# A change to a kernel

A Trainium2 kernel in raw Bass. Each change is traced through the code before it is run; then its result is given, and at the end why.

## The inputs

From the reference program:

~~~python
D_MODEL = 1024
BATCH = 1
SEQ = 1024
DEPTH = 2
DEC_BATCH = 1
DEC_SEQ = 32
PAST_LEN = 256
CHUNK = 64
N_MIXERS = 2
N_GDN_LAYERS = (DEPTH + 1) // 2
N_MLSTM_LAYERS = DEPTH // 2
GDN_HEADS = 8
GDN_DK = 128
GDN_DV = 128
GDN_KW = GDN_HEADS * GDN_DK
GDN_VW = GDN_HEADS * GDN_DV
GDN_QKV = 2 * GDN_KW + GDN_VW
GDN_IN = GDN_QKV + GDN_VW + 2 * GDN_HEADS
CONV_W = 4
DT_MIN = 1e-3
DT_MAX = 0.1
ML_HEADS = 8
ML_DK = 64
ML_DV = 128
ML_KW = ML_HEADS * ML_DK
ML_VW = ML_HEADS * ML_DV
ML_IN = 2 * ML_KW + 2 * ML_VW + 2 * ML_HEADS
FFN_HIDDEN = ((-(-8 * D_MODEL // 3)) + 255) // 256 * 256
RMS_EPS = 1e-6
L2_EPS = 1e-6
NEG = -1e30
kernel_name = "hybrid_gdn_mlstm_streaming_step"
_drawn_inputs = setup_inputs
def setup_inputs(seed: int = 0) -> dict:
    key = jax.random.key(seed)
    ks = jax.random.split(key, 24)
    f32 = jnp.float32
    NG, NM = N_GDN_LAYERS, N_MLSTM_LAYERS
    def nrm(k, shape, s):
        return s * jax.random.normal(k, shape, f32)
    dt = jnp.exp(jax.random.uniform(ks[10], (NG, GDN_HEADS), f32, math.log(DT_MIN), math.log(DT_MAX)))
    return {
        "x_prompt": nrm(ks[0], (BATCH, SEQ, D_MODEL), 1.0),
        "x_sample": nrm(ks[1], (DEC_BATCH, DEC_SEQ, D_MODEL), 1.0),
        "state_gdn_conv": nrm(ks[2], (NG, DEC_BATCH, CONV_W - 1, GDN_QKV), 1.0),
        "state_gdn_S": nrm(ks[3], (NG, DEC_BATCH, GDN_HEADS, GDN_DK, GDN_DV), 0.1),
        "state_mlstm_C": nrm(ks[4], (NM, DEC_BATCH, ML_HEADS, ML_DK, ML_DV), 0.3),
        "state_mlstm_n": nrm(ks[5], (NM, DEC_BATCH, ML_HEADS, ML_DK), 0.3),
        "state_mlstm_m": nrm(ks[6], (NM, DEC_BATCH, ML_HEADS), 1.0),
        "norm_mix": 1.0 + nrm(ks[7], (DEPTH, D_MODEL), 0.01),
        "gdn_w_in": nrm(ks[8], (NG, D_MODEL, GDN_IN), D_MODEL ** -0.5),
        "gdn_conv_w": nrm(ks[9], (NG, CONV_W, GDN_QKV), CONV_W ** -0.5),
        "gdn_a_log": jnp.log(jax.random.uniform(ks[11], (NG, GDN_HEADS), f32, 1.0, 16.0)),
        "gdn_dt_bias": dt + jnp.log(-jnp.expm1(-dt)),
        "gdn_norm": 1.0 + nrm(ks[12], (NG, GDN_DV), 0.01),
        "gdn_w_out": nrm(ks[13], (NG, GDN_VW, D_MODEL), GDN_VW ** -0.5),
        "ml_w_in": nrm(ks[14], (NM, D_MODEL, ML_IN), D_MODEL ** -0.5),
        "ml_b_i": nrm(ks[15], (NM, ML_HEADS), 0.1),
        "ml_b_f": 3.0 + nrm(ks[16], (NM, ML_HEADS), 0.5),
        "ml_norm": 1.0 + nrm(ks[17], (NM, ML_VW), 0.01),
        "ml_w_out": nrm(ks[18], (NM, ML_VW, D_MODEL), ML_VW ** -0.5),
        "norm_ffn": 1.0 + nrm(ks[19], (DEPTH, D_MODEL), 0.01),
        "ffn_w_gu": nrm(ks[20], (DEPTH, D_MODEL, 2 * FFN_HIDDEN), D_MODEL ** -0.5),
        "ffn_w_down": nrm(ks[21], (DEPTH, FFN_HIDDEN, D_MODEL), FFN_HIDDEN ** -0.5),
        "norm_final": 1.0 + nrm(ks[22], (D_MODEL,), 0.01),
    }
def setup_inputs(seed=0):
    import zlib
    import numpy as np
    out = dict(_drawn_inputs(seed))
    spreads = {}
    factors = {'gdn_norm': 5.902, 'ml_norm': 8.0, 'norm_ffn': 4.747, 'norm_final': 5.652}
    for name, (base, spread) in spreads.items():
        noise = np.random.default_rng([zlib.crc32(name.encode()), seed]).standard_normal(out[name].shape)
        drawn = base * np.exp(spread * noise) if base else spread * noise
        out[name] = __import__('jax').numpy.asarray(drawn.astype(out[name].dtype))
    for name, factor in factors.items():
        out[name] = (out[name] * factor).astype(out[name].dtype)
    return out
~~~

## The kernel

This version passes the check below. Parts that the changes do not touch are left out, as marked.

~~~python
import math
from contextlib import ExitStack
import concourse.bass as bass
from concourse import mybir
ALU = mybir.AluOpType
ACT = mybir.ActivationFunctionType
AX = mybir.AxisListType
F32 = mybir.dt.float32
F32R = mybir.dt.float32r
BF16 = mybir.dt.bfloat16
P = 128
PROMPT = 1024
SAMPLE = 32
TOK = PROMPT + SAMPLE
D = 1024
KB = D // P
NU = 3
UNIT = TOK // NU
HEADS = 8
DK, DV = 128, 128
MDK = 64
FFN = 2816
FB = FFN // P
TILES = 9
BATCHES = 3
HIST = 3
TAPS = 4
GCOL = PROMPT + HIST
CW = GCOL + SAMPLE
# ... lines 30 to 35 stand in the diff
def tile_cols(c):
    start = c * P if c < TILES - 1 else GCOL
    return slice(start, start + P)
def unit_cols(n):
    return slice(n * UNIT, (n + 1) * UNIT)
def semaphores(nc, ctx, tag, again=False):
    made = []
    def sem(name):
        if again:
            made.append(nc.alloc_semaphore(name=f"{tag}_{name}"))
            return made[-1]
        return ctx.enter_context(nc.semaphore(f"{tag}_{name}"))
# ... lines 48 to 53 left out
def split_product(pe, out, w_hi, w_lo, rhs_hi, rhs_lo, first, last):
    pe.matmul(out, w_hi, rhs_hi, start=first, stop=False)
    pe.matmul(out, w_hi, rhs_lo, start=False, stop=False)
    return pe.matmul(out, w_lo, rhs_hi, start=False, stop=last)
class Trunk:
    pass
# ... lines 60 to 89 stand in the diff
            op = nc.gpsimd.tensor_tensor(lo, st, hi.bitcast(F32), ALU.subtract)
        if 1 in halves:
# ... lines 92 to 97 stand in the diff
    def __init__(self, nc, tk, sem, buf, gain, slots, r):
        self.nc, self.tk, self.gain, self.slots, self.r = nc, tk, gain, slots, r
        self.g = buf("g", [P, KB], F32)
        self.g_in = sem("gain_landed")
        self.sq_done, self.ss_done, self.ln_done, self.r_done = sem("sq_done"), sem("ss_done"), sem("ln_done"), sem("r_done")
        self.h_done, self.hi_done = sem("h_done"), sem("hi_done")
        self.lo_done, self.pool_lo_done = sem("lo_done"), sem("pool_lo_done")
    def slot(self, n):
# ... lines 106 to 120 left out
        nc, tk, r = self.nc, self.tk, self.r
# ... lines 122 to 134 left out
        def high(n):
            for i, half in enumerate(self.HALVES):
                act.wait_ge(self.h_done, 2 * n + i + 1)
                nc.scalar.copy(tk.hi[:, half, unit_cols(n)], self.slot(n)[:, half]).then_inc(self.hi_done, 1)
# ... lines 139 to 151 left out
        nc, tk = self.nc, self.tk
        def low(n):
            dve.wait_ge(self.hi_done, 2 * n + 2)
            cols, mine = unit_cols(n), slice(self.BY_POOL, KB)
            nc.vector.tensor_tensor(tk.lo[:, mine, cols], self.slot(n)[:, mine],
                                    tk.hi[:, mine, cols].bitcast(F32), ALU.subtract).then_inc(self.lo_done, 1)
# ... lines 158 to 173 left out
        cols, mine = unit_cols(n), slice(0, self.BY_POOL)
# ... lines 175 to 178 left out
        sem = semaphores(nc, ctx, tag)
        buf = lambda s, *a: ctx.enter_context(nc.sbuf_tensor(f"{tag}_{s}", *a))
# ... lines 181 to 204 left out
    ps, x = tk.ps, tk.x
    with ExitStack() as ctx:
        sem = semaphores(nc, ctx, "load")
        buf = lambda s, *a: ctx.enter_context(nc.sbuf_tensor(f"load_{s}", *a))
        rows = buf("rows", [P, 3, D], F32)
        landed = [sem(f"rows_landed{s}") for s in range(3)]
# ... lines 211 to 271 left out
def store_phase(nc, tk, gain, y_prompt, y_sample):
    ps, x = tk.ps, tk.x
    H = KB // 2
    with ExitStack() as ctx:
        sem = semaphores(nc, ctx, "store")
        buf = lambda s, *a: ctx.enter_context(nc.sbuf_tensor(f"store_{s}", *a))
# ... lines 278 to 281 left out
        g_in, sq_done, ss_done, ln_done, r_done, y_done = (
            sem("gain_landed"), sem("sq_done"), sem("ss_done"), sem("ln_done"), sem("r_done"), sem("y_done"))
# ... lines 284 to 358 left out
def out_ffn_phase(nc, tk, w_out, gain, w_gu, w_down, tag):
    TURN = FB // 2
    B = 6
    U = 4 * NU + NU * KB
    H = KB // 2
    ps, x = tk.ps, tk.x
# ... lines 365 to 371 stand in the diff
        def load(sp, t):
            for b in range(4):
                ws.load(sp, t * B + (KB + b), b % 2, gu[:, :, bass.ds(t * (2 * P) + (b // 2 * P + b % 2 * FFN), P)])
# ... lines 375 to 381 stand in the diff
        silu, hid = work[:, 0:NU], work[:, NU:2 * NU]
# ... lines 383 to 390 stand in the diff
                                                        sem("ln_done"), sem("r_done"))
        unit_done = sem("unit_done")
        gate_done, silu_done, silu_r_done = sem("gate_done"), sem("silu_done"), sem("silu_r_done")
        hid_done, hi_done, lo_done = sem("hid_done"), sem("hid_hi_done"), sem("hid_lo_done")
        added = sem("added")
        DOWN = (6, 7, 1, 2)
        block = ctx.enter_context(nc.Block())
# ... lines 398 to 409 stand in the diff
                load(sp, t)
        @block.gpsimd
        def _(pool):
            ws.start(pool)
            pool.sem_inc(unit_done, U)
            pool.sem_inc(gate_done, NU)
# ... lines 416 to 423 stand in the diff
            with pool.Fori(1, TURN) as t:
                for b in range(B):
                    pool.wait_ge(unit_done, t * U + (NU * (b + 1) if b < 4 else U))
                    split(pool, t, b)
        @block.tensor
        def _(pe):
            def out_tile(n, m):
                i = n * KB + m
                if n == 0:
                    ws.wait_ready(pe, m)
# ... lines 434 to 440 stand in the diff
                pe.wait_ge(sq_summed, 2 * n + 2)
# ... lines 442 to 446 left out
            def turn(t, first):
                for b in range(4):
                    ws.wait_ready(pe, t * B + (KB + b))
                    for n in range(NU):
# ... lines 451 to 454 left out
                        if b == 0 and n >= 1:
# ... lines 456 to 462 stand in the diff
                    if first and b == 0:
                        sums(2)
                ws.wait_ready(pe, t * B + (KB + 5))
                for n in range(NU):
                    pe.wait_ge(hi_done, t * 6 + (NU + n + 1))
                    pe.wait_ge(lo_done, t * 6 + (2 * NU + n + 1))
                    for m in range(KB):
                        if first and n == 0 and m < 2:
                            pe.wait_ge(ln_done, NU)
# ... lines 472 to 482 stand in the diff
                        sums(n - 1)
# ... lines 484 to 487 left out
        def _(act):
# ... lines 489 to 499 left out
            def root(n):
                act.wait_ge(ss_done, n + 1)
                nc.scalar.activation(r[:, n], ps[:, 6 + n % 2, 0:UNIT], ACT.Ln, bias=tk.eps[:, 0:1],
                                     scale=1.0 / D).then_inc(ln_done, 1)
                act.wait_ge(ln_done, n + 1)
# ... lines 505 to 512 stand in the diff
            with act.Fori(0, TURN) as t:
                for j in range(2):
# ... lines 515 to 517 left out
                    for n in range(NU):
                        act.wait_ge(hid_done, t * 6 + (j * NU + NU + n + 1))
                        act.wait_ge(unit_done, t * U + U)
                        nc.scalar.copy(hid_hi[:, j, n], hid[:, n]).then_inc(hi_done, 1)
# ... lines 522 to 528 stand in the diff
            def split_low(n, m):
                dve.wait_ge(x_hi_done, n * KB + m + 1)
                nc.vector.scalar_tensor_tensor(out=tk.lo[:, m, unit_cols(n)], in0=x[:, m, unit_cols(n)],
                                               scalar=g[:, m:m + 1], in1=tk.hi[:, m, unit_cols(n)].bitcast(F32),
                                               op0=ALU.mult, op1=ALU.subtract).then_inc(x_lo_done, 1)
            def sum_blocks(n, h):
                dve.wait_ge(sq_done, 2 * n + h + 1)
                if n:
# ... lines 537 to 546 stand in the diff
                    out_add(n, m)
# ... lines 548 to 580 left out
def gdn_phase(nc, tk, a):
    ps = tk.ps
    B = 4
    U = B * NU
    w_in = a["gdn_w_in"][0].rearrange("(k p) f -> p k f", p=P)
# ... lines 586 to 597 left out
    O_SQUARES = ((), (0,), (1,), (2,), (), (), ())
# ... lines 599 to 604 stand in the diff
        buf = lambda s, *a: ctx.enter_context(nc.sbuf_tensor(f"gdn_{s}", *a))
        ws = WeightStream(nc, tk, ctx, sem, "gdn", 2)
# ... lines 607 to 609 left out
        tails = buf("tails", [P, 2, HIST * 3, HEADS], F32)
        tail_rows = buf("tail_rows", [P, 2, P], F32)
        R = HIST * 3 * HEADS
        tails_turned, tails_copied, tails_out = sem("tails_turned"), sem("tails_copied"), sem("tails_out")
# ... lines 614 to 637 left out
        def load(sp, t, ahead, b):
            ws.load(sp, t * B + (ahead * B + b), b % 2, w_in[:, :, bass.ds(t * P + (ahead * P + b * D), P)])
        pro = gdn_prologue(nc, tk, sem, buf, a, w_in, ws, gates, conv_w, hist, gain, raw, qkv, tail_rows,
                           conv[0:2 * HEADS].rearrange("p a c -> p (a c)"))
        unit_done, evacuated = sem("unit_done"), sem("evacuated")
        conv_steps, conv_done, silu_done, z_silu_done = (sem("conv_steps"), sem("conv_done"), sem("silu_done"),
                                                         sem("z_silu_done"))
        taps_taken, frames_taken, cols_taken = sem("taps_taken"), sem("frames_taken"), sem("cols_taken")
        sq_done, ss_done, ln_done, rs_done, unit_len = (sem("sq_done"), sem("ss_done"), sem("ln_done"),
                                                        sem("rs_done"), sem("unit_len_done"))
        osq_done, oss_done, oln_done, ors_done = sem("osq_done"), sem("oss_done"), sem("oln_done"), sem("ors_done")
# ... lines 649 to 653 left out
        chain, y_done, vn_done, o_done, s_done = (sem("chain"), sem("y_done"), sem("vn_done"), sem("o_done"),
# ... lines 655 to 660 stand in the diff
            def weights(t, ahead, b):
                load(sp, t, ahead, b)
# ... lines 663 to 669 left out
            def head(t, ahead):
                for b in range(1, B) if ahead >= 1 else ():
                    weights(t, 1, b)
                if ahead == 2:
                    weights(t, 2, 0)
                store(t)
                if ahead >= 1:
                    sp.wait_ge(s_out, t * 32 + 64)
                    sp.sem_inc(ws.checked, 1)
                    states(t + 1)
# ... lines 680 to 682 left out
            for b in range(1, B):
                weights(0, 0, b)
            states(0)
            weights(0, 1, 0)
# ... lines 687 to 698 stand in the diff
            pool.sem_inc(evacuated, 2)
            pool.sem_inc(s_out, 32)
            def weights(t, ahead, b, halves):
                if 0 in halves and (b >= 2 or ahead >= 1):
                    pool.wait_ge(unit_done, t * U + (ahead * U + NU * (b - 1)))
                ws.split(pool, t * B + (ahead * B + b), b % 2, t * 32 + (ahead * 32 + b // 2 * 16 + 16), b % 2, halves)
# ... lines 705 to 712 left out
            def head(t, ahead):
                for r in range(BATCHES):
                    for l in range(LEVELS):
                        mask(t, r, l)
                        for first, k, b in ((2, 1, 1), (LEVELS + 1, 1, 2), (2 * LEVELS, 1, 3), (2 * LEVELS + 4, 2, 0)):
# ... lines 718 to 723 stand in the diff
                weights(0, 0, b, (0, 1))
            weights(0, 1, 0, (0, 1))
# ... lines 726 to 730 left out
        def _(pe):
            def piece(t, n, only_third=None):
                u, k = n // KB, n % KB
                b, cols = u // NU, unit_cols(u % NU)
                if n % (NU * KB) == 0:
# ... lines 736 to 742 stand in the diff
# ... lines 743 to 871 left out
# ... lines 872 to 884 stand in the diff
                act.wait_ge(unit_done, t * U + (u + 1))
                b, n = u // NU, u % NU
                src = ps[:, u % 2, 0:UNIT]
# ... lines 888 to 974 left out
            def head(t, more, past):
# ... lines 976 to 984 left out
                for r in range(BATCHES + 1):
                    if r < BATCHES:
                        prepare(t, r, pieces)
                    for l in range(LEVELS):
# ... lines 989 to 998 left out
                        for u in O_ROOTS[l] if r == 0 and past else ():
# ... lines 1000 to 1005 stand in the diff
                            nc.scalar.preload_act_table_set("natural_log_exp_and_others")
                        if more and (r, l) == (2, 4):
# ... lines 1008 to 1035 left out
            with act.Fori(1, HEADS - 1) as t:
                head(t, True, True)
            head(HEADS - 1, False, True)
            for n in range(NU):
# ... lines 1040 to 1045 stand in the diff
                return nc.vector.tensor_scalar(dst, src, 1.0, None, ALU.mult)
# ... lines 1047 to 1051 left out
            def convolve(h, ch, tap):
                src, slot = raw[:, ch % 2], ch % 2
# ... lines 1054 to 1146 left out
            def head(t, more, past):
                for r in range(BATCHES + 1):
                    if r < BATCHES:
                        prepare(t, r)
                    for l in range(LEVELS):
                        if r > 0 and 2 * l < 9:
                            chain_step(t, r - 1, 2 * l)
                        if r < BATCHES:
                            join(t, r, l)
                        for u in O_FINISH[l] if r == 0 and past else ():
                            finish(t - 1, u)
                        if r > 0 and 2 * l + 1 < 9:
                            chain_step(t, r - 1, 2 * l + 1)
                        if (r, l) == (0, 2):
                            dve.wait_ge(s_out, t * 32 + 32)
                            nc.vector.memset(state[:, 0], 0.0).then_inc(s_init, 1)
                            if more:
                                take_taps(t + 1)
                        if more and (r, l) in taps:
                            if (r, l) == (2, 1):
                                dve.wait_ge(prep_done, t * 15 + 15)
                            convolve(t + 1, *taps[r, l])
                        if more and r == BATCHES:
                            for i in SCALED[l]:
                                if i == 3:
                                    dve.wait_ge(chain, t * 27 + 25)
                                scale(t + 1, i)
                if more:
                    dve.wait_ge(tok_done, t * 6 + 6)
                    take_columns(t + 1)
# ... lines 1177 to 1183 left out
                scale(0, i)
# ... lines 1185 to 1196 stand in the diff
    ab = buf("p_ab", [P, TILES, 2 * HEADS], F32)
# ... lines 1198 to 1200 left out
    small_in, w_landed = sem("p_small_in"), sem("p_w_landed")
    zeroed, w_hi, w_split = sem("p_zeroed"), sem("p_w_hi"), sem("p_w_split")
    turned, copied, ab_done, ab_copied = sem("p_turned"), sem("p_copied"), sem("p_ab_done"), sem("p_ab_copied")
# ... lines 1204 to 1210 stand in the diff
        sp.dma_start(rate[:], a["gdn_a_log"].to_broadcast([P, H])).then_inc(small_in, 16)
# ... lines 1212 to 1226 stand in the diff
        nc.gpsimd.memset(ab_t[:, TOK:TILES * P], -80.0).then_inc(zeroed, 1)
    def tensor(pe):
# ... lines 1229 to 1235 stand in the diff
        pe.transpose(ps[:, 7, 0:R], rows[0:R, 0], tk.ident[0:R, 0:R]).then_inc(turned, 1)
        pe.transpose(ps[:, 7, R:R + RH], rows[0:RH, 1], tk.ident[0:RH, 0:RH]).then_inc(turned, 1)
        pe.wait_ge(ab_copied, NU)
        pe.wait_ge(zeroed, 5)
# ... lines 1240 to 1310 left out
def mlstm_phase(nc, tk, a):
    ps = tk.ps
# ... lines 1313 to 1318 stand in the diff
    with ExitStack() as ctx:
        sem = semaphores(nc, ctx, "ml", again=True)
        buf = lambda s, *sh: ctx.enter_context(nc.sbuf_tensor(f"ml_{s}", *sh))
        ws = WeightStream(nc, tk, ctx, sem, "ml", 3, stages=3)
# ... lines 1323 to 1341 left out
        def load(sp, t, ahead, b):
# ... lines 1343 to 1349 stand in the diff
                ws.load(sp, t * B + (ahead * B + b), b, w_in[:, :, bass.ds(t * P + start, P)])
        full_rows = (qkv[MDK:P, 0:2, 0:TOK], qs[MDK:P], kw[:, :, :, MDK:P], state[MDK:P])
        pro = mlstm_prologue(nc, tk, sem, buf, a, w_in, ws, gates, gain, m_end, qkv, v_tok, num[0:2 * HEADS], full_rows)
        unit_done, evacuated = sem("unit_done"), sem("evacuated")
# ... lines 1354 to 1358 left out
        sq_done, ss_done, v_done, ln_done, rs_done = (sem("sq_done"), sem("ss_done"), sem("v_done"), sem("ln_done"),
# ... lines 1360 to 1365 stand in the diff
            def weights(t, ahead, b):
                load(sp, t, ahead, b)
            def states(t):
                sp.dma_start(state[0:MDK, 1, 0:DV], a["state_mlstm_C"][0, 0, t]).then_inc(s_in, 16)
                sp.dma_start(state[0:MDK, 1, DV:DV + 1], a["state_mlstm_n"][0, 0, t][:, None]).then_inc(s_in, 16)
# ... lines 1371 to 1376 left out
            def head(t, ahead):
                for b in range(1, B) if ahead >= 1 else ():
                    weights(t, 1, b)
                if ahead == 2:
                    weights(t, 2, 0)
                store(t)
                if ahead >= 1:
                    sp.wait_ge(s_out, t * 64 + 128)
                    sp.sem_inc(ws.checked, 1)
                    states(t + 1)
# ... lines 1387 to 1390 left out
            weights(0, 0, 2)
            states(0)
            weights(0, 1, 0)
# ... lines 1394 to 1405 stand in the diff
            pool.sem_inc(evacuated, 2)
            pool.sem_inc(s_out, 64)
            def weights(t, ahead, b):
                if ahead >= 1:
                    pool.wait_ge(unit_done, t * U + ((ahead - 1) * U + NU * (b + 1)))
                dmas = 32 if b == 0 else 16
                ws.split(pool, t * B + (ahead * B + b), b, t * dmas + (ahead * dmas + dmas), b)
# ... lines 1413 to 1416 left out
            weights(0, 1, 0)
            with pool.Fori(0, HEADS - 2) as t:
                for ahead, b in ((1, 1), (1, 2), (2, 0)):
# ... lines 1420 to 1425 stand in the diff
                u, third = n // 3, n % 3
                b, cols = u // NU, unit_cols(u % NU)
                if n % 9 == 0:
                    ws.wait_ready(pe, t * B + b)
# ... lines 1430 to 1436 stand in the diff
            def rows_of(bank, q, r):
# ... lines 1438 to 1494 left out
            def head(t, more):
                n = 0
                def pieces(count):
                    nonlocal n
                    for _ in range(count if more else 0):
                        piece(t + 1, n)
                        n += 1
                pe.wait_ge(cols_done, t + 1)
                pe.wait_ge(taken, t * 3 + 3)
                for r in range(BATCHES + 1):
                    if r < BATCHES:
                        prepare(t, r, pieces)
                    for i in range(BATCHES):
                        pieces(FILL[r] // BATCHES + (i < FILL[r] % BATCHES))
                        if r > 0:
                            chunk(t, r - 1, i)
                for u in range(NU):
                    pieces(2)
                    sums(t, u)
# ... lines 1514 to 1522 left out
        def _(act):
# ... lines 1524 to 1574 left out
            def head(t, more):
# ... lines 1576 to 1583 left out
                for r in range(BATCHES + 1):
                    if r < BATCHES:
                        prepare(t, r, pieces)
                    for i in range(BATCHES):
# ... lines 1588 to 1593 stand in the diff
                            nc.scalar.preload_act_table_set("natural_log_exp_and_others")
# ... lines 1595 to 1612 left out
                evacuate(0, u, True)
# ... lines 1614 to 1619 stand in the diff
                return nc.vector.tensor_scalar(dst, src, 1.0, None, ALU.mult)
# ... lines 1621 to 1662 left out
            def head(t, more):
# ... lines 1664 to 1690 left out
                for n in range(NU):
# ... lines 1692 to 1698 left out
                    nc.vector.tensor_tensor(dst, dst, cols, ALU.mult).then_inc(final_done, 1)
# ... lines 1700 to 1702 left out
                take_raw(0, j)
# ... lines 1704 to 1709 stand in the diff
    R = TILES * H
# ... lines 1711 to 1717 left out
    small_in, w_landed = sem("p_small_in"), sem("p_w_landed")
    zeroed, w_hi, w_split = sem("p_zeroed"), sem("p_w_hi"), sem("p_w_split")
# ... lines 1720 to 1741 stand in the diff
        nc.gpsimd.memset(v_tok[:, :, :, DV:DV + 1], 1.0).then_inc(zeroed, 1)
        for i, rest in enumerate(full_rows):
            pool.wait_ge(zeroed, 5 + i)
            nc.gpsimd.memset(rest, 0.0).then_inc(zeroed, 1)
        pool.wait_ge(zeroed, 5 + len(full_rows))
    def tensor(pe):
# ... lines 1748 to 1754 stand in the diff
        pe.wait_ge(zeroed, 5)
# ... lines 1756 to 1788 left out
        over = lambda t: t[:][:, None, :].to_broadcast([P, TILES, H])
# ... lines 1790 to 1832 left out
def build_trunk(nc, a):
    with ExitStack() as ctx:
        buf = lambda s, *sh: ctx.enter_context(nc.sbuf_tensor(s, *sh))
        tk = Trunk()
        tk.ps = ctx.enter_context(nc.psum_tensor("ps", [P, 8, 512], F32))
        tk.x_dram = nc.dram_tensor("x_kept", (P, KB, TOK), F32).ap()
        tk.ones, tk.ident, tk.upto = buf("ones", [P, P], F32), buf("ident", [P, P], F32), buf("upto", [P, P], F32)
# ... lines 1840 to 1845 stand in the diff
# ... lines 1846 to 1874 left out
~~~

## The check

Each version is built for the chip and then run in the instruction-level simulator with its race detector on. The run must end, and the outputs must be finite and agree with the reference within bounds. A version can fail by a data race, a semaphore race, a deadlock, NaN or inf, wrong values, a read of memory that it has not written, or a refusal by the build. The simulator fills memory that was never written with NaN and refuses most reads of bytes that still belong to an earlier tile.

## Change 1, to the kernel above

~~~diff
--- before.py
+++ after.py
@@ -30,6 +30,7 @@
 CPAD = GCOL + P
 CU = CW // NU
 LEVELS = 7
+KEPT = 2
 RMS_EPS = 1e-6
 L2_EPS = 1e-6
 NEG = -1e30
@@ -60,30 +61,36 @@
 class Parts:
     pass
 class WeightStream:
-    def __init__(self, nc, tk, ctx, sem, name, ring, stages=2):
-        self.nc, self.ring, self.stages, self.one = nc, ring, stages, tk.one
-        buf = lambda s, *a: ctx.enter_context(nc.sbuf_tensor(f"{name}_{s}", *a))
-        self.stage = buf("stage", [P, stages, KB, P], F32)
-        self.hi = buf("hi", [P, ring, KB, P], F32R)
-        self.lo = buf("lo", [P, ring, KB, P], F32R)
+    def __init__(self, nc, tk, ctx, sem, name, ring, stages=2, ahead=0):
+        self.nc, self.ring, self.stages, self.one, self.ahead = nc, ring, stages, tk.one, ahead
+        def slots(kept, s, count, dt):
+            own = count - KEPT
+            more = ctx.enter_context(nc.sbuf_tensor(f"{name}_{s}", [P, own, KB, P], dt)) if own else None
+            return [kept[:, i] for i in range(KEPT)] + [more[:, i] for i in range(own)]
+        self.stage = slots(tk.w_stage, "stage", stages, F32)
+        self.hi = slots(tk.w_hi, "hi", ring, F32R)
+        self.lo = slots(tk.w_lo, "lo", ring, F32R)
         self.landed = [sem(f"w_landed{s}") for s in range(stages)]
         self.hi_done = sem("w_hi_done")
         self.split_done = sem("w_split_done")
         self.checked, self.act_checked = sem("w_checked"), sem("act_checked")
     def start(self, pool):
-        pool.sem_inc(self.split_done, self.stages)
+        pool.sem_inc(self.split_done, self.stages + self.ahead)
+        if self.ahead:
+            pool.sem_inc(self.hi_done, 2 * self.ahead)
     def wait_stage(self, sp, j):
         sp.wait_ge(self.split_done, j + 1)
         sp.sem_inc(self.checked, 1)
     def load(self, sp, j, slot, src):
         self.wait_stage(sp, j)
-        sp.dma_start(self.stage[:, slot], src).then_inc(self.landed[slot], 16)
+        sp.dma_start(self.stage[slot], src).then_inc(self.landed[slot], 16)
     def split(self, pool, j, stage_slot, landed_count, ring_slot, halves=(0, 1)):
         nc = self.nc
-        pool.wait_ge(self.landed[stage_slot], landed_count)
+        if landed_count is not None:
+            pool.wait_ge(self.landed[stage_slot], landed_count)
         for h in halves:
             part = slice(h * KB // 2, (h + 1) * KB // 2)
-            st, hi, lo = (t[:, s, part] for t, s in ((self.stage, stage_slot), (self.hi, ring_slot), (self.lo, ring_slot)))
+            st, hi, lo = (t[s][:, part] for t, s in ((self.stage, stage_slot), (self.hi, ring_slot), (self.lo, ring_slot)))
             one = self.one[:][:, :, None].to_broadcast([P, KB // 2, P])
             nc.gpsimd.tensor_tensor(hi, st, one, ALU.mult).then_inc(self.hi_done, 1)
             pool.wait_ge(self.hi_done, j * 2 + (h + 1))
@@ -92,6 +99,35 @@
             op.then_inc(self.split_done, 1)
     def wait_ready(self, pe, j):
         pe.wait_ge(self.split_done, j + self.stages + 1)
+class HandOver:
+    HEADS_BEFORE = HEADS - 1
+    def __init__(self, nc, tk, sem, w_out):
+        self.nc, self.tk = nc, tk
+        self.w = w_out.rearrange("(k p) f -> p k f", p=P)
+        self.hi_done, self.lo_done = sem("heads_hi_done"), sem("heads_lo_done")
+        self.own_hi_done, self.own_lo_done = sem("last_hi_done"), sem("last_lo_done")
+        self.x_back = sem("x_back")
+    def weights(self, m):
+        return self.w[:, :, m * P:(m + 1) * P]
+    def high(self, k):
+        self.nc.scalar.copy(self.tk.hi[:, k], self.tk.x[:, k]).then_inc(self.hi_done, 1)
+    def low(self, pool, k):
+        pool.wait_ge(self.hi_done, k + 1)
+        self.nc.gpsimd.tensor_tensor(self.tk.lo[:, k], self.tk.x[:, k], self.tk.hi[:, k].bitcast(F32),
+                                     ALU.subtract).then_inc(self.lo_done, 1)
+    def fetch(self, sp, k):
+        sp.wait_ge(self.lo_done, k + 1)
+        sp.dma_start(self.tk.x[:, k], self.tk.x_dram[:, k]).then_inc(self.x_back, 16)
+    def fetched(self, sp):
+        sp.wait_ge(self.x_back, 16 * self.HEADS_BEFORE)
+    def own_high(self, n):
+        k, cols = self.HEADS_BEFORE, unit_cols(n)
+        self.nc.scalar.copy(self.tk.hi[:, k, cols], self.tk.x[:, k, cols]).then_inc(self.own_hi_done, 1)
+    def own_low(self, dve, n):
+        k, cols = self.HEADS_BEFORE, unit_cols(n)
+        dve.wait_ge(self.own_hi_done, n + 1)
+        self.nc.vector.tensor_tensor(self.tk.lo[:, k, cols], self.tk.x[:, k, cols], self.tk.hi[:, k, cols].bitcast(F32),
+                                     ALU.subtract).then_inc(self.own_lo_done, 1)
 class Norm:
     BY_POOL = 3
     HALVES = (slice(0, KB // 2), slice(KB // 2, KB))
@@ -365,7 +401,7 @@
     with ExitStack() as ctx:
         sem = semaphores(nc, ctx, tag)
         buf = lambda s, *a: ctx.enter_context(nc.sbuf_tensor(f"{tag}_{s}", *a))
-        ws = WeightStream(nc, tk, ctx, sem, tag, KB)
+        ws = WeightStream(nc, tk, ctx, sem, tag, KB, ahead=KEPT)
         w = w_out.rearrange("(k p) f -> p k f", p=P)
         gu = w_gu.rearrange("(k p) f -> p k f", p=P)
         dn = w_down.rearrange("(j p) (m c) -> p j m c", p=P, c=P)
@@ -375,7 +411,7 @@
             for j in range(2):
                 ws.load(sp, t * B + (KB + 4 + j), j, dn[:, t * 2 + j])
         def split(pool, t, b):
-            ws.split(pool, t * B + (KB + b), b % 2, t * 48 + (64 + b // 2 * 16 + 16), b)
+            ws.split(pool, t * B + (KB + b), b % 2, t * 48 + (32 + b // 2 * 16 + 16), b)
         g = buf("g", [P, KB], F32)
         r = buf("r", [P, NU, UNIT], F32)
         work = buf("work", [P, 2 * NU, UNIT], F32)
@@ -383,8 +419,7 @@
         sq, sq_sum = work[:, 0:H], work[:, H:H + 2]
         hid_hi = buf("hid_hi", [P, 2, NU, UNIT], F32R)
         hid_lo = buf("hid_lo", [P, 2, NU, UNIT], F32R)
-        g_in, x_in = sem("gain_landed"), [sem(f"x_landed{n}") for n in range(NU)]
-        o_hi_done, o_lo_done = sem("o_hi_done"), sem("o_lo_done")
+        g_in, x_in = sem("gain_landed"), sem("x_landed")
         out_done, out_added = sem("out_done"), sem("out_added")
         x_hi_done, x_lo_done = sem("x_hi_done"), sem("x_lo_done")
         sq_done, sq_summed, ss_done, ln_done, r_done = (sem("sq_done"), sem("sq_summed"), sem("ss_done"),
@@ -398,12 +433,8 @@
         @block.sync
         def _(sp):
             sp.dma_start(g[:], gain.rearrange("(k p) -> p k", p=P), allow_slow_non_contiguous=True).then_inc(g_in, 16)
-            for m in range(2):
-                ws.load(sp, m, m, w[:, :, m * P:(m + 1) * P])
-            for n in range(NU):
-                sp.wait_ge(o_lo_done, n + 1)
-                sp.dma_start(x[:, :, unit_cols(n)], tk.x_dram[:, :, unit_cols(n)]).then_inc(x_in[n], 16)
-            for m in range(2, KB):
+            sp.dma_start(x[:, KB - 1], tk.x_dram[:, KB - 1]).then_inc(x_in, 16)
+            for m in range(2 * KEPT, KB):
                 ws.load(sp, m, m % 2, w[:, :, m * P:(m + 1) * P])
             load(sp, 0)
             with sp.Fori(1, TURN) as t:
@@ -416,8 +447,8 @@
             pool.sem_inc(hid_done, NU)
             pool.sem_inc(lo_done, NU)
             pool.sem_inc(added, 4)
-            for m in range(KB):
-                ws.split(pool, m, m % 2, m // 2 * 16 + 16, m)
+            for m in range(KEPT, KB):
+                ws.split(pool, m, m % 2, (m // 2 - 1) * 16 if m >= 2 * KEPT else None, m)
             for b in range(B):
                 pool.wait_ge(out_done, 2 * KB + b + 1)
                 split(pool, 0, b)
@@ -434,7 +465,7 @@
                 if i >= B:
                     pe.wait_ge(out_added, i - B + 1)
                 for k in range(KB):
-                    mm = split_product(pe, ps[:, i % B, 0:UNIT], ws.hi[:, m, k], ws.lo[:, m, k],
+                    mm = split_product(pe, ps[:, i % B, 0:UNIT], ws.hi[m][:, k], ws.lo[m][:, k],
                                        tk.hi[:, k, unit_cols(n)], tk.lo[:, k, unit_cols(n)], k == 0, k == KB - 1)
                 mm.then_inc(out_done, 1)
             def sums(n):
@@ -456,7 +487,7 @@
                             pe.wait_ge(added, t * (NU * KB) + 4)
                         out = ps[:, b % 2 * NU + n, 0:UNIT]
                         for k in range(KB):
-                            mm = split_product(pe, out, ws.hi[:, b, k], ws.lo[:, b, k],
+                            mm = split_product(pe, out, ws.hi[b][:, k], ws.lo[b][:, k],
                                                tk.hi[:, k, unit_cols(n)], tk.lo[:, k, unit_cols(n)],
                                                k == 0, k == KB - 1)
                         mm.then_inc(unit_done, 1)
@@ -472,11 +503,10 @@
                         pe.wait_ge(added, t * (NU * KB) + (n * KB + m + 1))
                         for j in range(2):
                             mm = split_product(pe, ps[:, DOWN[m % 4], 0:UNIT],
-                                               ws.hi[:, 4 + j, m], ws.lo[:, 4 + j, m],
+                                               ws.hi[4 + j][:, m], ws.lo[4 + j][:, m],
                                                hid_hi[:, j, n], hid_lo[:, j, n], j == 0, j == 1)
                         mm.then_inc(unit_done, 1)
             for n in range(NU):
-                pe.wait_ge(o_lo_done, n + 1)
                 for m in range(KB):
                     out_tile(n, m)
                     if n >= 1 and m == 5:
@@ -505,8 +535,6 @@
                 nc.scalar.activation(r[:, n], r[:, n], ACT.Exp, scale=-0.5).then_inc(r_done, 1)
             nc.scalar.preload_act_table_set("natural_log_exp_and_others")
             for n in range(NU):
-                nc.scalar.copy(tk.hi[:, :, unit_cols(n)], x[:, :, unit_cols(n)]).then_inc(o_hi_done, 1)
-            for n in range(NU):
                 split_high(n)
                 square(n)
                 root(n)
@@ -522,7 +550,8 @@
         @block.vector
         def _(dve):
             def out_add(n, m):
-                dve.wait_ge(x_in[n], 16)
+                if m == KB - 1:
+                    dve.wait_ge(x_in, 16)
                 dve.wait_ge(out_done, n * KB + m + 1)
                 nc.vector.tensor_tensor(x[:, m, unit_cols(n)], x[:, m, unit_cols(n)],
                                         ps[:, (n * KB + m) % B, 0:UNIT], ALU.add).then_inc(out_added, 1)
@@ -537,10 +566,6 @@
                     dve.wait_ge(ss_done, n)
                 nc.vector.tensor_reduce(sq_sum[:, h], sq.rearrange("p k t -> p t k"), op=ALU.add,
                                         axis=AX.X).then_inc(sq_summed, 1)
-            for n in range(NU):
-                dve.wait_ge(o_hi_done, n + 1)
-                nc.vector.tensor_tensor(tk.lo[:, :, unit_cols(n)], x[:, :, unit_cols(n)],
-                                        tk.hi[:, :, unit_cols(n)].bitcast(F32), ALU.subtract).then_inc(o_lo_done, 1)
             dve.wait_ge(g_in, 16)
             for n in range(NU):
                 for m in range(KB):
@@ -599,6 +624,9 @@
     O_SUMS = ((), (), (0,), (1,), (2,), (), ())
     O_ROOTS = ((), (), (), (0,), (1,), (2,), ())
     O_FINISH = ((), (), (), (), (0,), (1,), (2,))
+    OVER_WEIGHTS = {(0, 5): (0,), (1, 5): (1,)}
+    OVER_HIGH = {(0, 0): (0,), (0, 1): (1,), (1, 0): (2,), (1, 1): (3,), (2, 0): (4,), (2, 1): (5,), (2, 2): (6,)}
+    OVER_LOW = {(0, 6): (0,), (1, 6): (1, 2), (2, 6): (3, 4, 5, 6)}
     NQ = 5
     with ExitStack() as ctx:
         sem = semaphores(nc, ctx, "gdn", again=True)
@@ -655,6 +683,7 @@
                                                   sem("s_done"))
         s_in, s_out, s_init = sem("state_landed"), sem("state_stored"), sem("state_zeroed")
         o_normed, final_done = sem("o_normed"), sem("final_done")
+        over = HandOver(nc, tk, sem, a["gdn_w_out"][0])
         block = ctx.enter_context(nc.Block())
         @block.sync
         def _(sp):
@@ -687,12 +716,21 @@
             with sp.Fori(0, HEADS - 2) as t:
                 head(t, 2)
             head(HEADS - 2, 1)
-            head(HEADS - 1, 0)
             for g, dst in enumerate((a["p_conv"], a["s_conv"])):
                 sp.wait_ge(tails_copied, g + 1)
                 sp.dma_start(dst[0, 0].rearrange("f (r c) -> (f r) c", c=P), tail_rows[0:R, g]).then_inc(tails_out, 16)
+            for m in range(KEPT):
+                ws.load(sp, HEADS * B + m, m, over.weights(m))
+            for m in range(KEPT, 2 * KEPT):
+                ws.load(sp, HEADS * B + m, m % 2, over.weights(m))
+            for k in range(over.HEADS_BEFORE):
+                over.fetch(sp, k)
+            head(HEADS - 1, 0)
             sp.wait_ge(s_out, HEADS * 32 + 32)
             sp.wait_ge(tails_out, 32)
+            over.fetched(sp)
+            for slot in ws.landed:
+                sp.wait_ge(slot, HEADS * 32 + 32)
         @block.gpsimd
         def _(pool):
             pro.gpsimd(pool)
@@ -718,6 +756,12 @@
                             half = r * LEVELS + l - first
                             if half in (0, 1) and ahead >= k:
                                 weights(t, k, b, (half,))
+                        if ahead == 0:
+                            for m in OVER_WEIGHTS.get((r, l), ()):
+                                pool.wait_ge(unit_done, HEADS * U - NU * (1 - m))
+                                ws.split(pool, HEADS * B + m, m, HEADS * 32 + 16, m)
+                            for k in OVER_LOW.get((r, l), ()):
+                                over.low(pool, k)
             weights(0, 0, 0, (0, 1))
             pool.wait_ge(pro.ab_done, NU)
             for b in range(1, B):
@@ -736,7 +780,7 @@
                     ws.wait_ready(pe, t * B + b)
                 if k == 0:
                     pe.wait_ge(evacuated, t * U + (u + 1))
-                mm = split_product(pe, ps[:, u % 2, 0:UNIT], ws.hi[:, b % 2, k], ws.lo[:, b % 2, k],
+                mm = split_product(pe, ps[:, u % 2, 0:UNIT], ws.hi[b % 2][:, k], ws.lo[b % 2][:, k],
                                    tk.hi[:, k, cols], tk.lo[:, k, cols], k == 0, k == KB - 1)
                 if k == KB - 1:
                     mm.then_inc(unit_done, 1)
@@ -872,13 +916,13 @@
             head(0, True, False)
             with pe.Fori(1, HEADS - 1) as t:
                 head(t, True, True)
+            pe.wait_ge(frames_taken, HEADS * 9)
+            pe.wait_ge(evacuated, HEADS * U + 2)
+            for g in range(2):
+                pe.transpose(ps[0:R, g, 0:P], tails[:, g].rearrange("p f h -> p (f h)"), tk.ident[:]).then_inc(tails_turned, 1)
             head(HEADS - 1, False, True)
             for n in range(NU):
                 o_sums(HEADS - 1, n)
-            pe.wait_ge(frames_taken, HEADS * 9)
-            pe.wait_ge(oln_done, HEADS * 3)
-            for g in range(2):
-                pe.transpose(ps[0:R, g, 0:P], tails[:, g].rearrange("p f h -> p (f h)"), tk.ident[:]).then_inc(tails_turned, 1)
         @block.scalar
         def _(act):
             def evacuate(t, u, first):
@@ -1000,6 +1044,10 @@
                             o_root(t - 1, u)
                         for u in O_SQUARES[l] if r == 0 and past else ():
                             o_square(t - 1, u)
+                        for k in OVER_HIGH.get((r, l), ()) if not more else ():
+                            act.wait_ge(unit_done, HEADS * U)
+                            act.wait_ge(final_done, (HEADS - 1) * 3)
+                            over.high(k)
                         if more and (r, l) == (2, 2):
                             silu(t + 1, 0)
                         if not more and (r, l) == (2, 4):
@@ -1040,6 +1088,9 @@
                 o_square(HEADS - 1, n)
             for n in range(NU):
                 o_root(HEADS - 1, n)
+            for n in range(NU):
+                act.wait_ge(final_done, (HEADS - 1) * 3 + n + 1)
+                over.own_high(n)
         @block.vector
         def _(dve):
             def take(dst, src):
@@ -1185,12 +1236,15 @@
             head(0, True, False)
             with dve.Fori(1, HEADS - 1) as t:
                 head(t, True, True)
+            for g in range(2):
+                dve.wait_ge(tails_turned, g + 1)
+                nc.vector.tensor_copy(tail_rows[0:R, g], ps[0:R, g, 0:P]).then_inc(tails_copied, 1)
             head(HEADS - 1, False, True)
             for n in range(NU):
                 finish(HEADS - 1, n)
-            for g in range(2):
-                dve.wait_ge(tails_turned, g + 1)
-                nc.vector.tensor_copy(tail_rows[0:R, g], ps[0:R, g, 0:P]).then_inc(tails_copied, 1)
+            for n in range(NU):
+                over.own_low(dve, n)
+            dve.wait_ge(over.own_lo_done, NU)
 def gdn_prologue(nc, tk, sem, buf, a, w_in, ws, gates, conv_w, hist, gain, raw, qkv, rows, ab_t):
     ps = tk.ps
     R, RH = TAPS * 3 * HEADS, HIST * 3 * HEADS
@@ -1204,7 +1258,7 @@
     step = sem("p_gate_steps")
     H = HEADS
     def sync(sp):
-        sp.dma_start(ws.stage[:, 1, :, 0:2 * H], w_in[:, :, 4 * D:4 * D + 2 * H]).then_inc(w_landed, 16)
+        sp.dma_start(ws.stage[1][:, :, 0:2 * H], w_in[:, :, 4 * D:4 * D + 2 * H]).then_inc(w_landed, 16)
         sp.dma_start(rows[0:R, 0], a["gdn_conv_w"][0].rearrange("f (r c) -> (f r) c", c=P)).then_inc(small_in, 16)
         sp.dma_start(rows[0:RH, 1], a["state_gdn_conv"][0, 0].rearrange("f (r c) -> (f r) c", c=P)).then_inc(small_in, 16)
         sp.dma_start(gain[:], a["gdn_norm"].rearrange("a p -> p a"), allow_slow_non_contiguous=True).then_inc(small_in, 16)
@@ -1212,15 +1266,15 @@
         sp.dma_start(dtb[:], a["gdn_dt_bias"].to_broadcast([P, H])).then_inc(small_in, 16)
     def gpsimd(pool):
         ws.start(pool)
-        nc.gpsimd.memset(ws.hi[:, 1].bitcast(F32), 0.0).then_inc(zeroed, 1)
-        nc.gpsimd.memset(ws.lo[:, 1].bitcast(F32), 0.0).then_inc(zeroed, 1)
+        nc.gpsimd.memset(ws.hi[1].bitcast(F32), 0.0).then_inc(zeroed, 1)
+        nc.gpsimd.memset(ws.lo[1].bitcast(F32), 0.0).then_inc(zeroed, 1)
         pool.wait_ge(zeroed, 2)
         pool.wait_ge(w_landed, 16)
-        st = ws.stage[:, 1, :, 0:2 * H]
-        nc.gpsimd.tensor_tensor(ws.hi[:, 1, :, 0:2 * H], st,
+        st = ws.stage[1][:, :, 0:2 * H]
+        nc.gpsimd.tensor_tensor(ws.hi[1][:, :, 0:2 * H], st,
                                 tk.one[:][:, :, None].to_broadcast([P, KB, 2 * H]), ALU.mult).then_inc(w_hi, 1)
         pool.wait_ge(w_hi, 1)
-        nc.gpsimd.tensor_tensor(ws.lo[:, 1, :, 0:2 * H], st, ws.hi[:, 1, :, 0:2 * H].bitcast(F32),
+        nc.gpsimd.tensor_tensor(ws.lo[1][:, :, 0:2 * H], st, ws.hi[1][:, :, 0:2 * H].bitcast(F32),
                                 ALU.subtract).then_inc(w_split, 1)
         nc.gpsimd.memset(raw[:, :, 0:HIST], 0.0).then_inc(zeroed, 1)
         nc.gpsimd.memset(qkv[:, :, CW:CPAD], 0.0).then_inc(zeroed, 1)
@@ -1229,7 +1283,7 @@
         pe.wait_ge(w_split, 1)
         for n in range(NU):
             for k in range(KB):
-                mm = split_product(pe, ps[:, 4 + n, 0:UNIT], ws.hi[:, 1, k], ws.lo[:, 1, k],
+                mm = split_product(pe, ps[:, 4 + n, 0:UNIT], ws.hi[1][:, k], ws.lo[1][:, k],
                                    tk.hi[:, k, unit_cols(n)], tk.lo[:, k, unit_cols(n)], k == 0, k == KB - 1)
             mm.then_inc(ab_done, 1)
         pe.wait_ge(small_in, 80)
@@ -1313,6 +1367,7 @@
     B = 3
     U = B * NU
     FILL = (3, 4, 4, 4)
+    OVER_HIGH = {(0, 1): (0,), (0, 2): (1,), (1, 0): (2,), (1, 1): (3,), (1, 2): (4,), (2, 1): (5,), (2, 2): (6,)}
     W_QK = HEADS * MDK
     w_in = a["ml_w_in"][0].rearrange("(k p) f -> p k f", p=P)
     NQ = 5
@@ -1343,7 +1398,7 @@
             if b == 0:
                 ws.wait_stage(sp, t * B + ahead * B)
                 for h in range(2):
-                    sp.dma_start(ws.stage[:, 0, :, h * MDK:(h + 1) * MDK],
+                    sp.dma_start(ws.stage[0][:, :, h * MDK:(h + 1) * MDK],
                                  w_in[:, :, bass.ds(t * MDK + (ahead * MDK + h * W_QK), MDK)]).then_inc(ws.landed[0], 16)
             else:
                 start = 2 * W_QK + (b - 1) * D + ahead * P
@@ -1360,6 +1415,7 @@
                                                       sem("rs_done"))
         negative_done, den2_done, clamped = sem("negative_done"), sem("den2_done"), sem("clamped")
         o_normed, final_done, m_out = sem("o_normed"), sem("final_done"), sem("m_stored")
+        over = HandOver(nc, tk, sem, a["ml_w_out"][0])
         block = ctx.enter_context(nc.Block())
         @block.sync
         def _(sp):
@@ -1394,12 +1450,21 @@
             with sp.Fori(0, HEADS - 2) as t:
                 head(t, 2)
             head(HEADS - 2, 1)
-            head(HEADS - 1, 0)
             sp.wait_ge(pro.step, 56)
             for g, name in enumerate(("p", "s")):
                 sp.dma_start(a[f"{name}_m"][0], m_end[0:1, g]).then_inc(m_out, 16)
+            for m in range(2 * KEPT):
+                sp.wait_ge(ws.split_done, HEADS * B + (m + 1 if m < KEPT else m + 2))
+                sp.sem_inc(ws.checked, 1)
+                sp.dma_start(ws.stage[m % 2], over.weights(m)).then_inc(ws.landed[m % 2], 16)
+            for k in range(over.HEADS_BEFORE):
+                over.fetch(sp, k)
+            head(HEADS - 1, 0)
             sp.wait_ge(s_out, HEADS * 64 + 64)
             sp.wait_ge(m_out, 32)
+            over.fetched(sp)
+            sp.wait_ge(ws.landed[0], HEADS * 32 + 32)
+            sp.wait_ge(ws.landed[1], HEADS * 16 + 32)
         @block.gpsimd
         def _(pool):
             pro.gpsimd(pool)
@@ -1420,6 +1485,11 @@
                     weights(t, ahead, b)
             for b in range(1, B):
                 weights(HEADS - 2, 1, b)
+            for m in range(KEPT):
+                pool.wait_ge(unit_done, (HEADS - 1) * U + NU * (m + 1))
+                ws.split(pool, HEADS * B + m, m, HEADS * (32, 16)[m] + 16, m)
+            for k in range(over.HEADS_BEFORE):
+                over.low(pool, k)
         @block.tensor
         def _(pe):
             def piece(t, n):
@@ -1430,7 +1500,7 @@
                 if third == 0:
                     pe.wait_ge(evacuated, t * U + max(u + 1, 2))
                 for k in range(3 * third, min(3 * third + 3, KB)):
-                    mm = split_product(pe, ps[:, u % 2, 0:UNIT], ws.hi[:, b, k], ws.lo[:, b, k],
+                    mm = split_product(pe, ps[:, u % 2, 0:UNIT], ws.hi[b][:, k], ws.lo[b][:, k],
                                        tk.hi[:, k, cols], tk.lo[:, k, cols], k == 0, k == KB - 1)
                 if third == 2:
                     mm.then_inc(unit_done, 1)
@@ -1588,6 +1658,10 @@
                         pieces(FILL[r] // BATCHES + (i < FILL[r] % BATCHES))
                         if r > 0:
                             chunk(t, r - 1, i)
+                        for k in OVER_HIGH.get((r, i), ()) if not more else ():
+                            act.wait_ge(unit_done, HEADS * U)
+                            act.wait_ge(final_done, (HEADS - 1) * 3)
+                            over.high(k)
                         if (r, i) == (2, 0):
                             for u in range(NU):
                                 gate(t, u)
@@ -1614,6 +1688,9 @@
             with act.Fori(0, HEADS - 1) as t:
                 head(t, True)
             head(HEADS - 1, False)
+            for n in range(NU):
+                act.wait_ge(final_done, (HEADS - 1) * 3 + n + 1)
+                over.own_high(n)
         @block.vector
         def _(dve):
             def take(dst, src):
@@ -1704,6 +1781,9 @@
             with dve.Fori(0, HEADS - 1) as t:
                 head(t, True)
             head(HEADS - 1, False)
+            for n in range(NU):
+                over.own_low(dve, n)
+            dve.wait_ge(over.own_lo_done, NU)
 def mlstm_prologue(nc, tk, sem, buf, a, w_in, ws, gates, gain, m_end, qkv, v_tok, ab_t, full_rows):
     ps = tk.ps
     H = HEADS
@@ -1720,22 +1800,22 @@
     ab_done, ab_copied, step = sem("p_if_done"), sem("p_if_copied"), sem("p_steps")
     flat = lambda t: t.rearrange("p c h -> p (c h)")
     def sync(sp):
-        sp.dma_start(ws.stage[:, 2, :, 0:2 * H], w_in[:, :, 3 * D:3 * D + 2 * H]).then_inc(w_landed, 16)
+        sp.dma_start(ws.stage[2][:, :, 0:2 * H], w_in[:, :, 3 * D:3 * D + 2 * H]).then_inc(w_landed, 16)
         sp.dma_start(gain[:], a["ml_norm"][0].rearrange("(h p) -> p h", p=P), allow_slow_non_contiguous=True).then_inc(small_in, 16)
         sp.dma_start(bias_i[:], a["ml_b_i"].to_broadcast([P, H])).then_inc(small_in, 16)
         sp.dma_start(bias_f[:], a["ml_b_f"].to_broadcast([P, H])).then_inc(small_in, 16)
         sp.dma_start(m_end[:, 1], a["state_mlstm_m"][0].to_broadcast([P, H])).then_inc(small_in, 16)
     def gpsimd(pool):
         ws.start(pool)
-        nc.gpsimd.memset(ws.hi[:, 2].bitcast(F32), 0.0).then_inc(zeroed, 1)
-        nc.gpsimd.memset(ws.lo[:, 2].bitcast(F32), 0.0).then_inc(zeroed, 1)
+        nc.gpsimd.memset(ws.hi[2].bitcast(F32), 0.0).then_inc(zeroed, 1)
+        nc.gpsimd.memset(ws.lo[2].bitcast(F32), 0.0).then_inc(zeroed, 1)
         pool.wait_ge(zeroed, 2)
         pool.wait_ge(w_landed, 16)
-        st = ws.stage[:, 2, :, 0:2 * H]
-        nc.gpsimd.tensor_tensor(ws.hi[:, 2, :, 0:2 * H], st,
+        st = ws.stage[2][:, :, 0:2 * H]
+        nc.gpsimd.tensor_tensor(ws.hi[2][:, :, 0:2 * H], st,
                                 tk.one[:][:, :, None].to_broadcast([P, KB, 2 * H]), ALU.mult).then_inc(w_hi, 1)
         pool.wait_ge(w_hi, 1)
-        nc.gpsimd.tensor_tensor(ws.lo[:, 2, :, 0:2 * H], st, ws.hi[:, 2, :, 0:2 * H].bitcast(F32),
+        nc.gpsimd.tensor_tensor(ws.lo[2][:, :, 0:2 * H], st, ws.hi[2][:, :, 0:2 * H].bitcast(F32),
                                 ALU.subtract).then_inc(w_split, 1)
         nc.gpsimd.memset(qkv[:, :, TOK:TILES * P], 0.0).then_inc(zeroed, 1)
         nc.gpsimd.memset(ab_t[:, TOK:TILES * P], 0.0).then_inc(zeroed, 1)
@@ -1748,7 +1828,7 @@
         pe.wait_ge(w_split, 1)
         for n in range(NU):
             for k in range(KB):
-                mm = split_product(pe, ps[:, 4 + n, 0:UNIT], ws.hi[:, 2, k], ws.lo[:, 2, k],
+                mm = split_product(pe, ps[:, 4 + n, 0:UNIT], ws.hi[2][:, k], ws.lo[2][:, k],
                                    tk.hi[:, k, unit_cols(n)], tk.lo[:, k, unit_cols(n)], k == 0, k == KB - 1)
             mm.then_inc(ab_done, 1)
         pe.wait_ge(ab_copied, NU)
@@ -1840,6 +1920,8 @@
         tk.later_neg = buf("later_neg", [P, P], F32)
         tk.joins = buf("joins", [P, LEVELS, P], BF16)
         tk.eps, tk.one, tk.log_dk = buf("eps", [P, 1], F32), buf("one", [P, 1], F32), buf("log_dk", [P, 1], F32)
+        tk.w_stage = buf("w_stage", [P, KEPT, KB, P], F32)
+        tk.w_hi, tk.w_lo = buf("w_hi", [P, KEPT, KB, P], F32R), buf("w_lo", [P, KEPT, KB, P], F32R)
         tk.hi, tk.lo = buf("act_hi", [P, KB, TOK], F32R), buf("act_lo", [P, KB, TOK], F32R)
         tk.x = buf("x", [P, KB, TOK], F32)
         load_phase(nc, tk, a["x_prompt"], a["x_sample"])
~~~

### Trace

1. Hunks in order.
- `KEPT = 2` is new.
- `WeightStream`: stage, hi and lo become lists whose first two entries are the trunk's `w_stage`, `w_hi`, `w_lo`. `ahead` raises the seeds of `split_done` and `hi_done`, and `landed_count` may be None.
- New `HandOver`: high, low and fetch of `x` blocks 0..6, plus the unit-wise halves of block 7.
- Out/FFN phase: `ahead=KEPT`, landed constant 64 becomes 32, the own splits of `x` are gone, `x_in` is one semaphore, and only block 7 is fetched.
- GDN: tables `OVER_WEIGHTS`, `OVER_HIGH`, `OVER_LOW`; sync, pool, PE, ACT and DVE work around the last head; tail transposes moved before it.
- mLSTM: the same hand-over with its own `OVER_HIGH`. Prologues are re-indexed only. Trunk buffers are added.

2. List indexing. `ws.hi[m][:, k]` on a `[P, KB, P]` slice gives the same `[P, P]` operand as `ws.hi[:, m, k]`. With ring 2 and stages 2, `own` is 0 and no tensor is made; mLSTM's third slot and FFN's six others come from `more`. Slots 0 and 1 move from each phase to the trunk, so the peak of a phase with a stream hardly grows. Phases without a stream gain 2·4 KiB for each of three buffers, 24 KiB per partition. For the norm, store, GDN and mLSTM phases no total can be formed from the printed lines.

3. GDN weight stream. `split_done` starts at 2. The loads j = 32, 33 wait for 33, 34, which are splits 0..30 and 0..31, so each stage's last user is done. Load 34 waits for 35, which is split 32. The pool splits 32 at (0, 5) with landed 8·32+16 = 272; each head lands 32 per stage, so 256 plus 16 fits. Its ring slot 0 was last read by b = 2 of head 7: `HEADS * U - NU * (1 - 0)` = 93, which covers b = 0..2. For m = 1 it is 96. Both hold. The final landed wait of 288 covers loads 34 and 35.

4. FFN seeds. `ahead=2` gives `split_done` 4 and `hi_done` 4, as if splits 0 and 1 were done. `wait_ready` of j = 0 needs 3 and finds 4. Split 2 and split 3 take None, relying on the landed waits that end the sync stream of the previous phase. Load 4 waits for 5, which is split 2. Its landed count is (4//2−1)·16 = 16, which is the first load of slot 0 here; m = 6 gives 32. After four own loads per phase the counts are 32 and 32, and `split(pool, 0, 0)` wants 32+16 = 48. The constants agree.

5. mLSTM stream. Seed 3. m = 0 waits for 25, hence 22 splits, the last being j = 21, b = 0 of head 7. m = 1 waits for 26, j = 22. m = 2 waits for 28, which is split 24, the hand-over's first. Landed counts are 256+16 and 128+16. The pool's `unit_done` waits, 63+3 and 63+6, cover the last readers of ring slots 0 and 1. Consistent.

6. GDN tails. PE waits for `evacuated` 98, which is the seed 2 plus 96 units, and all units of head 7 run as pieces during head 6. `frames_taken` 72 is incremented in left-out lines; its 9 per head matches the q, k and v units, but those lines cannot be checked. DVE copies the rows before its head 7, so no DVE step of head 7 is needed first. Whether a left-out matmul of head 7 uses bank 0 or 1 is not visible.

7. The sync queue in GDN: fetches now precede `head(HEADS - 1, 0)`, that is, `store(7)`. Does head 7 need that store? The DVE wait at (0, 2) is `t * 32 + 32` = 256, which is the seed 32 plus the stores of heads 0..6. It does not depend on store 7. No cycle here, provided the fetches can go on.

8. The fetches need `lo_done`, which needs `hi_done` from ACT. ACT's added lines, inside the level loop of `head(t, more, past)`, are:
`act.wait_ge(unit_done, HEADS * U)` and `act.wait_ge(final_done, (HEADS - 1) * 3)`, then `over.high(k)`.
`unit_done` 96 is reached from head 6's pieces. The second wait wants 21. At which trip is it first met? `OVER_HIGH` has `(0, 0): (0,)`, so at r = 0, l = 0 of head 7, after `prepare(7, 0)`.

9. Who brings `final_done` to 21? The added `own_high` waits for 21+n+1 for units n of head 7, so there are three per head, and the last head's come from `finish(HEADS - 1, n)`. The increment itself is in left-out lines, but pool's visible seeds after `pro.gpsimd(pool)` are only `evacuated` and `s_out`. So 21 means the finishes of heads 0..6. DVE calls `finish(t - 1, u)` at r = 0 for `u in O_FINISH[l]`, and `O_FINISH` is `((), (), (), (), (0,), (1,), (2,))`. The finishes of head 6 therefore run in head 7, at (0, 4), (0, 5), (0, 6). When ACT reaches (0, 0) of head 7, the count is at most 6·3 = 18.

10. Could DVE get to `finish(6, 0)` while ACT stands? The finish of a unit needs its reciprocal root, made by ACT in `o_root(6, 0)`. `O_ROOTS` is `((), (), (), (0,), (1,), (2,), ())`, so ACT issues it at (0, 3). `O_SQUARES` has its first entry at l = 1. Both lie after the wait at (0, 0) in ACT's own stream. For l = 0 nothing of head 6 is issued before the wait. The Trainium skill's PSUM page calls the ScalarE queue strict FIFO, so a later square cannot pass the wait. ACT waits for 21; DVE can finish at most what has a root; the root waits behind ACT. That is a closed cycle on every schedule.

11. Is there an escape in the left-out bodies? Only if `finish` used no root or `final_done` were incremented elsewhere. `finish(HEADS - 1, n)` follows `o_root(HEADS - 1, n)` in the tail of the head streams, and `ors_done` exists for this hand-over. An escape is improbable.

12. mLSTM for contrast: DVE's `final_done` increments stand at the end of `head(t, more)` itself, for the same t, so 21 is reached by the end of DVE's head 6, before ACT's point (0, 1) of head 7 blocks anything it needs. The same wait is satisfiable there.

13. Remaining places. `high` reads `x` blocks of finished heads and overwrites `tk.hi` after all units have been read; `low` waits for `hi_done`; `fetch` waits for `lo_done` before overwriting `x`. `own_low` on DVE waits for `own_hi_done`. The orders are sound once they run.

14. Weighing: the stream counts close, and bank use in the tail move is unseen. The certain fault is ACT's wait for `final_done` 21 at (0, 0) of GDN's head 7, whose last three increments depend on ACT's later `o_square` and `o_root`. The forecast is a deadlock in the first mixer's last head.

Verdict before the run: it deadlocks (chance of passing: 5 in 100).

### Result

The version deadlocked.

~~~text
DeadlockException: Deadlock detected!
simulate(): machine quiescent with 11 timeline(s) still parked — deadlock:
  Core 0: PE waits for ACT, ACT waits for DVE, DVE waits for PE.
  The program has branches, so an instruction said to be still to come may never run.
  Core 0: PE is stuck at I-3155 (EventSemaphore, just before kernel.py:842): gdn_wz_copied (Sem163) is 148 and must be >= 149. ACT I-4322 (TensorCopy, kernel.py:1007) would add 1, but comes 1 instruction after I-4320, where ACT is stuck; 19 more instructions would add to it.
  Core 0: ACT is stuck at I-4320 (TensorCopy, kernel.py:113): gdn_final_done (Sem174) is 18 and must be >= 21. DVE I-5518 (TensorTensor, kernel.py:1197) would add 1, but comes 14 instructions after I-5494, where DVE is stuck; 5 more instructions would add to it.
  Core 0: DVE is stuck at I-5494 (TensorTensor, kernel.py:1172): gdn_pz_done (Sem164) is 253 and must be >= 254. PE I-3158 (Matmult, kernel.py:842) would add 1, but comes 3 instructions after I-3155, w
~~~

## Trying a fix

Steps 9 and 10 found it: ACT is parked at `gdn_final_done` 18, wanting 21, in `high` at kernel.py:113. `high(k)` reads only `x[:, k]`, so it needs 3·(k+1). The mLSTM wait stays, as step 12 holds.

~~~diff
--- before.py
+++ after.py
@@ -1047,5 +1047,5 @@
                         for k in OVER_HIGH.get((r, l), ()) if not more else ():
                             act.wait_ge(unit_done, HEADS * U)
-                            act.wait_ge(final_done, (HEADS - 1) * 3)
+                            act.wait_ge(final_done, (k + 1) * 3)
                             over.high(k)
                         if more and (r, l) == (2, 2):
~~~

Blocks 0 to 5 need at most 18, which the run had reached. Block 6 needs 21 at (2, 2), after ACT's roots at r = 0, (0, 3) to (0, 5), and DVE's finishes up to (0, 6), so the cycle opens. No count or space changes. The remaining risk is what the deadlock hid: the earlier tail transposes in banks 0 and 1 against left-out matmuls of head 7, and the FFN start. Chance of passing: 80 in 100.

The patched version passed the check.

The pass confirms the per-block count in GDN and runs the mLSTM hand-over with its wait for 21 unedited, which the deadlocked run never reached; the patched version was not run on a chip. The patch cures the fault: each copy still waits for the finishes of its own block, at its place in `OVER_HIGH`, and no overlap or part of the change is given up. That `finish(t, u)` of a head writes only block `t` of `x`, on which the count `(k + 1) * 3` rests, stands in left-out lines; the pass with the race detector on supports it.

## Why change 1 failed

A wait can be met only if every increment it counts can be made without the waiting engine's later instructions. The Trainium skill's PSUM page supplies the premise: ScalarE's queue is strict FIFO. Before the change the high parts of `x` were made in the out/FFN phase, in a later block than all the finishes, so ACT had no such wait ahead of its roots in GDN's last head.

A chip would hang too: the debugging page lists an unsatisfiable set of semaphore waits as a cause of hangs.

The trace in hindsight. The forecast was right, and steps 8 to 10 decided it. Step 10 closed the cycle through `o_root(6, 0)`. That link is blocked too, but the printed cycle closes earlier, through `gdn_wz_copied` and `gdn_pz_done`, whose waits stand in left-out lines.

Step 6 rested on left-out `frames_taken` increments and bank use, step 9 on an unseen increment, and step 11 called an escape "improbable". The result settles 9 and 11. The pass of the patched version supports steps 3 to 6 and 13 for the simulator. It also bears out step 12: the mLSTM wait for 21 was left as the change wrote it, and that phase ran to its end.

To carry over. When a change adds a wait inside a software-pipelined loop, count how many increments of that semaphore can exist at that loop position, including the tables that defer the previous trip's work, and check whether the waiting engine itself must issue something later to produce the rest.
